# A change to a kernel

A Trainium2 kernel in raw Bass. Each change is traced through the code before it is run; then its result is given, and at the end why.

## The inputs

From the reference program:

~~~python
D_MODEL = 1024
BATCH = 1
SEQ = 256
DEPTH = 2
N_MIXERS = 3
NORM_EPS = 1e-6
ROPE_THETA = 500000.0
NEG_INF = -1e30
POS_OFFSET_MAX = 4096
DILATED_PAIRS = ((128, 1), (512, 4), (2048, 16))
A_GROUPS = len(DILATED_PAIRS)
A_HEAD_DIM = 128
A_HEADS = D_MODEL // A_HEAD_DIM
ROT_DIM = A_HEAD_DIM // 4
B_HEAD_DIM = 64
B_HEADS = D_MODEL // B_HEAD_DIM
B_DECAY_LORA = 64
B_ICLR_LORA = 64
B_GATE_LORA = 128
B_N_MU = 8
B_DECAY_SCALE = math.exp(-0.5)
B_GN_EPS = 64e-5
C_HEADS = D_MODEL // 64
C_Q_LORA = 384
C_KV_LORA = 128
C_NOPE = 64
C_ROPE = ROT_DIM
C_V = 64
Q_BLOCK = 128
D_FF = 2816
N_EXPERTS = 8
TOP_K = 2
D_FF_EXPERT = 3584
kernel_name = "hybrid_dilated_rwkv7_mla_moe_encoder"
~~~

The reference program's inputs, by name, type and shape:

~~~text
x: float32 [1, 256, 1024]
positions: int32 [1, 256]
ln_mix: float32 [2, 1024]
ln_ffn: float32 [2, 1024]
a_wqkv: float32 [1, 1024, 9216]
a_qk_norm: float32 [1, 2, 3, 128]
a_wo: float32 [1, 1024, 1024]
b_mu: float32 [1, 8, 1024]
b_wrkv: float32 [1, 3, 1024, 1024]
b_w0: float32 [1, 2, 1024]
b_w1: float32 [1, 2, 1024, 64]
b_w2: float32 [1, 2, 64, 1024]
b_a0: float32 [1, 2, 1024]
b_a1: float32 [1, 2, 1024, 64]
b_a2: float32 [1, 2, 64, 1024]
b_g1: float32 [1, 1024, 128]
b_g2: float32 [1, 128, 1024]
b_kk: float32 [1, 1024]
b_ka: float32 [1, 1024]
b_rk: float32 [1, 1024]
b_lnx: float32 [1, 2, 1024]
b_wo: float32 [1, 1024, 1024]
c_wa: float32 [0, 1024, 544]
c_qa_norm: float32 [0, 384]
c_kva_norm: float32 [0, 128]
c_wq_b: float32 [0, 384, 1536]
c_wkv_b: float32 [0, 128, 2048]
c_qk_norm: float32 [0, 2, 96]
c_wo: float32 [0, 1024, 1024]
f_w13: float32 [1, 1024, 5632]
f_w2: float32 [1, 2816, 1024]
m_router: float32 [1, 1024, 8]
m_w13: float32 [1, 8, 1024, 7168]
m_w2: float32 [1, 8, 3584, 1024]
~~~

## The kernel

This version passes the check below. Parts that the changes do not touch are left out, as marked.

~~~python
import collections
import math
from contextlib import ExitStack
import numpy as np
import concourse.bass as bass
from concourse import mybir
F32 = mybir.dt.float32
I32 = mybir.dt.int32
ALU = mybir.AluOpType
ACT = mybir.ActivationFunctionType
AX = mybir.AxisListType.X
P = 128
D = 1024
S = 256
T = S // P
KB = D // P
# ... lines 17 to 23 left out
FFE = 3584
EXPERTS = 8
RH = 64
RQ = 256
NQ = D // RQ
RHD = D // RH
COLS = (slice(0, RH), slice(RH, P))
QUADS = tuple(slice(32 * a, 32 * a + 32) for a in range(4))
# ... lines 32 to 35 left out
SLOT = 4096
WORDS = 57040
UPS = 3 * (FFE // 512)
R = 6
RQ_SLOTS = 4
# ... lines 41 to 43 left out
U_QKV = 18
U_AWO = 2
U_FF = 17
FF_UPS = FF // 256
FF_DOWNS = U_FF - FF_UPS
DOWN_BANK = {"P3": 0, "P1": 1, "P2": 3, "P4": 4, "P6": 5, "P5": 6, "P7": 7}
U_RKV = 6
U_BWO = 2
U_DENSE = U_QKV + U_AWO + U_FF + U_RKV + U_BWO
U_EXPERT = 21
GE = FFE // 256
CAP = 96
OVER = 6
LIGHT = 64
RANK_AT = (0, 4, 1, 5, 2, 6, 3, 7)
IS_LIGHT = tuple(r >= 4 for r in RANK_AT)
# ... lines 60 to 66 stand in the diff
C_TRI = C_FREQ + 16
C_TIE = C_TRI + 8 * P
C_HALF = C_TIE + 64
C_ROW = C_HALF + 2
C_CEN = C_ROW + P
C_RANK = C_CEN + 4 * P
C_ROOM = C_RANK + EXPERTS
C_FORCE = C_ROOM + 2 * EXPERTS
C_ALL = C_FORCE + EXPERTS
U16, UOFF, L16, LOFF, UI, US, LI, LS = range(8)
def constants():
# ... lines 78 to 92 left out
    for n, m in enumerate([(r < q) & same, (r < q) & ~same, (r > q) & same, (r > q) & ~same, r <= q, r < q, r >= q, r > q]):
# ... lines 94 to 99 left out
    first, last = (i < P // 2)[:, None].astype(np.float32), (i >= P // 2)[:, None].astype(np.float32)
    for n, m in enumerate([(r <= q) - first, (r < q) - first, (r >= q) - last, (r > q) - last]):
# ... lines 102 to 106 left out
class Steps:
    def __init__(self, eng, sem):
        self.eng, self.sem, self.n = eng, sem, 0
    def link(self, ins):
        self.n += 1
        ins.then_inc(self.sem, 1)
        self.eng.wait_ge(self.sem, self.n)
def expert_plan(first):
    order, u = [], first
    for g in range(GE):
# ... lines 117 to 119 left out
    order.append(("down", GE // 2 - 1, u))
    return order
def build(nc, x_in, xp_in, pos_in, const_in, mask_in, vec_in, rows_in, qk_rows, qk_cols, wqkv, awo, wrkv, w0, w1, w2, a0, a1, a2,
          g1, g2, bwo, fw13, fw2, router, mw13, mw2, out):
    ctx = ExitStack()
    with ctx:
        arena = ctx.enter_context(nc.sbuf_tensor("arena", [P, WORDS], F32))
        ps = ctx.enter_context(nc.psum_tensor("ps", [P, 8, 512], F32))
        def sem(name):
            return ctx.enter_context(nc.semaphore(name))
        class Region:
            def __init__(self, at, end):
                self.at, self.end = at, end
            def take(self, *shape, parts=P):
# ... lines 134 to 136 left out
                assert self.at <= self.end, (self.at, self.end)
# ... lines 138 to 143 left out
        ring = [fixed.take(SLOT) for _ in range(R)]
        x = fixed.take(T, D)
# ... lines 146 to 161 left out
        attn = m.take(T, D)
# ... lines 163 to 172 left out
        m = Region(RQ_SLOTS * SLOT, R * SLOT)
# ... lines 174 to 176 left out
        assert m.take(KB, S).offset == hT.offset
# ... lines 178 to 187 left out
        xn = m.take(T, D)
# ... lines 189 to 212 left out
        yb = m.take(D)
        assert m.at <= WORDS - 3 * SLOT
        m = Region(WORDS - 3 * SLOT, WORDS)
        dense_slot, late_slot, tenth = (m.take(SLOT) for _ in range(3))
        LATE_AT = m.at - 2 * SLOT
        m = Region(union, WORDS)
        ring += [late_slot, m.take(SLOT), dense_slot, tenth]
        m = Region(union, WORDS)
        rkv = m.take(3, T, D)
# ... lines 222 to 238 left out
        ff_room = [[m.take(SLOT // 4) for _ in range(3)] for _ in range(2)]
# ... lines 240 to 280 left out
        assert m.at <= LATE_AT
# ... lines 282 to 285 left out
        m = Region(after_pads + 6 * KB * S + 6 * KB * LORA, WORDS - SLOT)
        par_l = m.take(4, RQ, parts=LORA + 1)
        lent12 = Region(SLOT, 3 * SLOT)
# ... lines 289 to 296 left out
        lent = Region(3 * SLOT, 5 * SLOT)
# ... lines 298 to 303 left out
        lent = Region(5 * SLOT, R * SLOT)
# ... lines 305 to 307 left out
        lent = Region(0, SLOT)
        zl = [[lent.take(4, P) for _ in range(2)] for _ in range(2)]
        lent = Region(0, SLOT)
# ... lines 311 to 323 left out
        slot_full = [sem(f"slot_full{i}") for i in range(R + 4)]
        in_x = [sem("in_x0"), sem("in_x1")]
        in_const, in_vec, in_small, in_mask, out_done = sem("in_ident"), sem("in_vec"), sem("in_small"), sem("in_mask"), sem("out_done")
# ... lines 327 to 329 left out
        tables, qkgain = sem("tables"), sem("qkgain")
        proj_ready, proj_taken = sem("proj_ready"), sem("proj_taken")
        sums_ok, copied, combined = sem("operand_sums_ok"), sem("copied"), sem("combined")
        sq_ready, ms_ready, rt_ready, turned_in, rope_ready = (sem(n) for n in ("sq_ready", "ms_ready", "rt_ready", "ff_rows_turned_in", "rope_ready"))
        qkT_ps, qkT_sb = sem("qkT_ps"), sem("qkT_sb")
        sc_ps, masked, maxed, prob_rdy, pT_ps, pT_sb, o_ps, o_sb = (sem(n) for n in ("sc_ps", "masked", "maxed", "prob_rdy", "pT_ps", "pT_sb", "o_ps", "o_sb"))
        oT_ps, oT_sb = sem("oT_ps"), sem("oT_sb")
        wo_ps, x_done = sem("wo_ps"), sem("x_done")
        turned_ps, sg_sb, hid_sb, dn_ps, dn_taken = (sem(n) for n in ("ff_rows_turned", "sg_sb", "hid_sb", "dn_ps", "dn_taken"))
        lg_ps, lg_soft = sem("lg_ps"), sem("lg_shifted_then_exp")
# ... lines 340 to 347 stand in the diff
        gate_ps, gn_last, db_ready = (sem(n) for n in ("gate_ps", "gn_ms_then_rt", "db_ready"))
        in_par = sem("in_par")
        in_rowA = [sem("in_rowA0"), sem("in_rowA1")]
        in_rowB = [sem("in_rowB0"), sem("in_rowB1")]
        class Pair:
            def __init__(self, name):
                self.ps, self.sb = sem(name + "_ps"), sem(name + "_sb")
        def chain(q, late, d):
            return q * 4 + late * 2 + d + 1
# ... lines 357 to 376 left out
        def copy_of(n, name):
            if name == "first":
# ... lines 379 to 394 left out
        def ff_copy(i, name):
            if name == "first":
# ... lines 397 to 402 left out
        def down_sum(j, name):
            first = FF_S0 + 4 * FF_UPS + 8 * j
            order = ("T1", "T3", "T2", "T4", "S1", "S3", "S2", "S4")
            return first + order.index(name) + 1
# ... lines 407 to 425 left out
        for n in range(U_BWO):
            free[u0 + n] = (wo_ps, 7 + n)
        MOE0 = U_DENSE
        H_DONE = (16, 32, 48, 64)
        MOE_END = MOE0 + EXPERTS * U_EXPERT
        plans = [expert_plan(MOE0 + n * U_EXPERT) for n in range(EXPERTS)]
        slot_in_turn = [u % RQ_SLOTS if u < U_QKV else u % R for u in range(MOE0)]
        in_line = collections.deque((9, 3, 4, 5, 0, 6, 8, 1, 2, 7))
        for u in range(MOE0, MOE_END):
# ... lines 435 to 444 stand in the diff
            return ring[slot_of(u)]
        def quarter(u, i, j):
            return unit(u).rearrange("p (k n) -> p k n", n=512)[:, 4 * i:4 * i + 4, 256 * j:256 * j + 256]
        def tokens_of(t, i):
            return hT[:, 4 * i:4 * i + 4, t * P:(t + 1) * P]
        def down_quarter(j, i, n):
            h = down_blocks(j)
            return unit(DN0 + j)[:, 0:2 * h * D].rearrange("p (k n) -> p k n", n=D)[:, h * i:h * i + h, 512 * n:512 * n + 512]
        for n, plan in enumerate(plans):
            for kind, g, u in plan:
                if kind == "down":
                    free[u] = (down_ps, n * (GE // 2) + g + 1)
                elif IS_LIGHT[n]:
                    free[u] = (up_ps, RUNS0[n] + g + 1)
# ... lines 459 to 464 stand in the diff
            return stat[:, 2 + t:3 + t]
        def qk_tile(n, t):
            return n // 9 * 12 + n % 9 // 3 * 4 + n % 3 * 2 + t
        def tile_half(n, t, half):
            if n % 3 < 2:
                return qn[:, n % 3, t].rearrange("p h d -> p (h d)")[:, 256 * half:256 * half + 256]
            return v[:, t, n % 9 // 3, 256 * half:256 * half + 256]
        @block.sync
        def _(sp):
            def halves(u, dst, src):
                for a, b in zip(dst, src):
                    sp.dma_start(a, b).then_inc(slot_full[slot_of(u)], 16)
            def square(u, w):
                s = unit(u).rearrange("p (k n) -> p k n", n=512)
                w = w.rearrange("(k p) n -> p k n", p=P)
                halves(u, (s[:, 0:4], s[:, 4:8]), (w[:, 0:4], w[:, 4:8]))
            def ff_unit(kind, u, w13, wd, ff, rows=512):
                if kind == "up":
                    s = unit(u).rearrange("p (k n) -> p k n", n=512)
                    halves(u, (s[:, :, 0:256], s[:, :, 256:512]), w13)
                else:
                    n = rows // P
                    s = unit(u)[:, 0:n * D].rearrange("p (k n) -> p k n", n=D)
                    halves(u, (s[:, 0:n // 2], s[:, n // 2:n]), (wd[:, 0:n // 2], wd[:, n // 2:n]))
# ... lines 489 to 501 left out
            for u in range(U_QKV):
# ... lines 503 to 509 left out
                col = (kind * GROUPS + g) * D + hg * 512
                wait_free(u)
                if u == 0:
                    s, w = unit(u).rearrange("p (k n) -> p k n", n=512), wqkv[:, col:col + 512].rearrange("(k p) n -> p k n", p=P)
                    sp.dma_start(s[:, 0:4], w[:, 0:4]).then_inc(in_half, 16)
                    halves(u, (s[:, 4:6], s[:, 6:8]), (w[:, 4:6], w[:, 6:8]))
# ... lines 516 to 529 left out
            def lora_params(q):
                c = q * RQ
                for j, (wj, w_bias) in enumerate(((w2[0], w0[0]), (w2[1], w0[1]), (a2[0], a0[0]), (a2[1], a0[1]))):
                    sp.dma_start(par_l[0:LORA, j], wj[:, c:c + RQ]).then_inc(in_par, 16)
                    sp.dma_start(par_l[LORA:LORA + 1, j], w_bias[c:c + RQ].unsqueeze(0)).then_inc(in_par, 16)
            sp.wait_ge(x_done, 4)
            for j, w in enumerate((w1[0], w1[1], a1[0], a1[1])):
                sp.dma_start(lw1[:, j], w.rearrange("(k p) n -> p k n", p=P)).then_inc(in_lora, 16)
            sp.dma_start(lg1, g1.rearrange("(k p) n -> p k n", p=P)).then_inc(in_lora, 16)
            lora_params(0)
            for n in range(U_RKV):
                wait_free(RKV0 + n)
                square(RKV0 + n, wrkv[n // 2, :, (n % 2) * 512:(n % 2 + 1) * 512])
            def expert_unit(u, e):
# ... lines 544 to 549 stand in the diff
            def key_rows(q):
                sp.dma_start(rowsA[q % 2], rows_in[0:3, q * RQ:(q + 1) * RQ].partition_broadcast(P)).then_inc(in_rowA[q % 2], 16)
            def gate_params(q):
                sp.dma_start(par_g[q % 2], g2[:, q * RQ:(q + 1) * RQ]).then_inc(in_rowB[q % 2], 16)
                sp.dma_start(rowsB[q % 2], rows_in[3:5, q * RQ:(q + 1) * RQ].partition_broadcast(P)).then_inc(in_rowB[q % 2], 16)
            def diagonal_blocks(q):
                sp.wait_ge(X.sb, 4 * (q + 1))
                if q:
                    sp.wait_ge(lane_in, 32 * q)
                for b in range(8):
                    c = slice(b * BLK, (b + 1) * BLK)
# ... lines 561 to 564 left out
                for half, dst in ((slice(0, RH), lin), (slice(RH, P), lin_x)):
                    sp.dma_start(dst[half].rearrange("p i k -> p (i k)"), xd.rearrange("m b i k -> (m b) (i k)")[half]).then_inc(lane_in, 16)
# ... lines 567 to 575 left out
                for b in range(8):
                    c = slice(b * BLK, (b + 1) * BLK)
# ... lines 578 to 606 left out
            def first_free(u):
                slot = slot_of(u)
# ... lines 609 to 617 left out
                    sp.wait_ge(lg_ps, T)
            e = 0
            for u in range(MOE0, MOE_END):
                n, at = (u - MOE0) // U_EXPERT, (u - MOE0) % U_EXPERT
                if n and at == 0:
                    sp.wait_ge(order_ok, 1)
                    e = sp.value_load(expert_no[0:1, n:n + 1], min_val=0, max_val=EXPERTS - 1)
                if u < MOE0 + R + 4:
                    first_free(u)
# ... lines 627 to 639 stand in the diff
                            s, c = freed[u - MOE_END - R]
                            if s is up_ps:
                                sp.wait_ge(s, j * UPS + (RUNS0[FULL] + c))
                            else:
# ... lines 644 to 652 stand in the diff
            def run(o, pairs, **kw):
                for n, (a, b) in enumerate(pairs):
                    last = mm(o, a, b, start=(n == 0), stop=(n == len(pairs) - 1))
                return last
            def by_halves(o, pairs):
                for n, (a, b) in enumerate(pairs):
                    for c in COLS:
                        last = mm(o[c], a[:, c], b, start=(n == 0), stop=(n == len(pairs) - 1))
                return last
# ... lines 662 to 686 left out
            def out_products(t, n, ks):
                w = unit(U_QKV + n).rearrange("p (k n) -> p k n", n=512)
# ... lines 689 to 704 left out
            def ff_first_unit(between):
                arrived(pe, FF0)
                w = unit(FF0).rearrange("p (k n) -> p k n", n=512)
# ... lines 708 to 721 left out
            def ff_up(i):
# ... lines 723 to 728 left out
                pe.wait_ge(copied, ff_copy(i, "first"))
# ... lines 730 to 789 left out
            for hg in range(HG):
# ... lines 791 to 804 left out
                def first_unit():
                    w = unit(0).rearrange("p (k n) -> p k n", n=512)
                    for half in range(2):
                        if half:
# ... lines 809 to 811 left out
                        for t in range(T):
                            for k in range(4 * half, 4 * half + 4):
                                pe.wait_ge(rms_h, KB * t + max(k + 1, 2))
                                last = mm(ps[:, 2 * t, :], hT[:, k, t * P:(t + 1) * P], w[:, k, :], start=(k == 0), stop=(k == KB - 1))
                            if half:
# ... lines 817 to 827 left out
                def product_s2(n):
                    pe.wait_ge(copied, copy_of(n, "first"))
# ... lines 830 to 892 left out
                def scores(j):
# ... lines 894 to 897 left out
                    q = slice(t * P, (t + 1) * P)
# ... lines 899 to 903 left out
                for j in range(8):
# ... lines 905 to 917 left out
                    hc = slice(h * HEAD, (h + 1) * HEAD)
# ... lines 919 to 938 left out
            for k in range(KB):
                pe.wait_ge(mix_ready, k + 1)
                for n in range(2):
                    w = unit(RKV0 + n).rearrange("p (k n) -> p k n", n=512)
# ... lines 943 to 947 left out
            for bank in range(2):
                pe.wait_ge(mix_ready, (2 * bank + 3) * KB)
                for k in range(KB):
                    for a, r in enumerate(COLS):
# ... lines 952 to 957 left out
            def project(c):
# ... lines 959 to 962 left out
                w = unit(RKV0 + 2 * j + n).rearrange("p (k n) -> p k n", n=512)
# ... lines 964 to 993 left out
            def operands(q, i):
# ... lines 995 to 1001 left out
                for done, bank, first, second in ((tA, b, o["E"][:, t, 1], o["E"][:, t, 0]), (tB, b + 1, o["inv"][:, t], o["kt"][:, t])):
                    for pr in range(2):
                        c = slice(pr * P, (pr + 1) * P)
                        pe.transpose(ps[:, bank, (2 * pr) * P:(2 * pr + 1) * P], first[:, c], ident)
                        last = pe.transpose(ps[:, bank, (2 * pr + 1) * P:(2 * pr + 2) * P], second[:, c], ident)
                    last.then_inc(done.ps, 1)
            def system(q, i):
# ... lines 1009 to 1012 left out
                for h in range(4):
                    r, pr = slice(h % 2 * RH, h % 2 * RH + RH), h // 2
                    last = run(ps[:, b + h % 2, pr * P:(pr + 1) * P], [(ar[r, pr, 0, :], bk[i][r, pr, 0, :])])
                last.then_inc(X.ps, 1)
            def pairings(q, i):
# ... lines 1018 to 1020 left out
                for pr in range(2):
                    for f in range(2):
                        r = slice(f * RH, f * RH + RH)
# ... lines 1024 to 1027 left out
                for pr in range(2):
                    for f in range(2):
                        r = slice(f * RH, f * RH + RH)
# ... lines 1031 to 1033 left out
            def add_y(t, h, lhsT, rhs, first=False, last=False):
                at = t * RQ + h * RH
                for c in COLS:
                    ins = mm(ps[c, 4, at:at + RH], lhsT[:, c], rhs, start=first, stop=last, skip_group_check=True)
                return ins
            def values(q, i):
# ... lines 1040 to 1049 left out
                for h in range(4):
                    add_y(t, h, gm23[i % 2][1][:, h, :], value(q, t, h), first=(i == 0 and h == 0))
# ... lines 1052 to 1061 left out
            def chain_of(q, late):
                turn = [16 * late]
                def four(done, of, by, width=P, rows=slice(0, P)):
                    bank = 5 + turn[0] % 3
                    turn[0] += 1
                    for h in range(4):
                        o = ps[rows, bank, h * width:(h + 1) * width]
                        product = by_halves if width == RH and rows == slice(0, P) else run
# ... lines 1070 to 1075 left out
            def head_turn(q):
# ... lines 1077 to 1120 left out
                late_rows = (slice(RH, P), slice(0, RH))
# ... lines 1122 to 1156 left out
                for d in range(2):
                    pe.wait_ge(ke_ok[d], 2 * (q + 1))
                    k = keb[q % 2][d]
                    for h in range(4):
                        r, c = slice(h % 2 * RH, h % 2 * RH + RH), slice(h * RH, (h + 1) * RH)
# ... lines 1162 to 1190 left out
                for d in range(2):
                    need(z5, 1, d)
                    for h in range(4):
                        r, at = slice(h % 2 * RH, h % 2 * RH + RH), d * S + h // 2 * P
# ... lines 1195 to 1238 left out
            w = [unit(BWO0 + n).rearrange("p (k n) -> p k n", n=512) for n in range(2)]
# ... lines 1240 to 1277 left out
            def gather_half(b, half, width, back=None):
                if half and back is not None:
                    pe.wait_ge(pickT_sb, back)
                for k in range(4):
                    f = (4 * half + k) * P
                    last = run(ps[:, (7, 4)[half], k * P:k * P + width], [(xn[:, t, f:f + P], pick[:, b, t, 0:width]) for t in range(T)])
                last.then_inc(picked_ps, 1)
            def scatter(results, b, back, width):
                pe.wait_ge(y_sb, results)
                pe.wait_ge(pickT_sb, back)
                for k in range(4):
                    t, h = k // 2, k % 2
# ... lines 1290 to 1297 stand in the diff
                    return last
                def down_quarters(g, w, first, end):
                    for k in range(4):
                        for a, r in enumerate(QUADS):
                            last = mm(ps[r, 6, 0:256], hidT[:, g % 2, k, 64:CAP], w[:, k, a * 256:(a + 1) * 256],
                                      start=(first and k == 0), stop=(end and k == 3), skip_group_check=True)
                    return last
                pair = []
# ... lines 1306 to 1312 stand in the diff
                        if p >= 2:
                            pe.wait_ge(hide_sb, runs + (per * (p - 2) + g % 2 + 1))
                        for k in range(KB):
                            if g == 0 and k % 4 == 0:
                                pe.wait_ge(picked_sb, c * 2 + (k // 4 - 1))
                            for a, r in enumerate(COLS):
                                last = mm(ps[r, g % 4, 0:256], picked[:, b, k, 0:64], w[:, k, a * 256:(a + 1) * 256], start=(k == 0), stop=(k == KB - 1))
                        last.then_inc(up_ps, 1)
                        pair.append(w)
                        if g % 2 and not light:
                            if p >= 2:
                                pe.wait_ge(hide_sb, runs + (3 * (p - 2) + 3))
                            if between is not None:
                                bank_back(n, p)
                            for k in range(KB):
                                for a, r in enumerate(QUADS):
                                    last = mm(ps[r, (7, 4)[p % 2], 0:256], picked[:, b, k, 64:CAP], pair[a % 2][:, k, a // 2 * 256:a // 2 * 256 + 256],
                                              start=(k == 0), stop=(k == KB - 1))
                            last.then_inc(up_ps, 1)
                        if g % 2:
                            pair = []
                            if between is not None:
                                between(p)
                    else:
                        w = unit(u).rearrange("p (k n) -> p k n", n=D)
                        first, end = g == 0, g == GE // 2 - 1
                        pe.wait_ge(hidT_sb, n * (GE // 2) + (g + 1))
# ... lines 1340 to 1346 stand in the diff
                        else:
                            down_quarters(g, w, first, end)
                            down_halves(g, w, first, end).then_inc(down_ps, 1)
            pe.wait_ge(rms_xn, 6)
            pe.wait_ge(pick_ok, 2)
            gather_half(0, 0, CAP)
            gather_half(0, 1, CAP)
            def bank_back(n, p):
                if p == 0 and n:
                    pe.wait_ge(back_sb, 4 * (n - 1))
                elif p in (4, 5) and n + 1 < EXPERTS:
                    pe.wait_ge(picked_sb, 2 * (n + 1) + (p - 3))
                elif p and n:
                    pe.wait_ge(back_sb, 4 * (n - 1) + (1, 2, 3, None, None, 4)[p - 1])
            def side_work(n, p):
                if p and not IS_LIGHT[n]:
                    pe.wait_ge(hide_sb, RUNS0[n] + 3 * (p - 1) + 3)
                if p in (0, 1, 2, 5) and n:
                    k, e = (0, 1, 2, None, None, 3)[p], n - 1
                    if k == 0:
                        pe.wait_ge(y_sb, RESULTS0[n])
                        pe.wait_ge(pickT_sb, n)
                    elif k == 2:
                        pe.wait_ge(back_sb, 4 * e + 1)
                    elif k == 3 and n + 1 < EXPERTS:
                        pe.wait_ge(picked_sb, 2 * (n + 1) + 1)
                    elif k == 3:
                        pe.wait_ge(back_sb, 4 * e + 2)
                    t, h = k // 2, k % 2
                    run(ps[:, (4, 7)[p % 2], :], [(pickT[0:ROOM[e], e % 2, t, :], yb[0:ROOM[e], h * 512:(h + 1) * 512])]).then_inc(back_ps, 1)
                elif p in (3, 4) and n + 1 < EXPERTS:
                    if p == 3:
                        pe.wait_ge(pick_ok, 2 * (n + 2))
                    if n:
                        pe.wait_ge(back_sb, 4 * (n - 1) + (p - 1))
# ... lines 1382 to 1385 left out
            def one_expert(n, before_last=None):
                expert(n, RUNS0[n], RESULTS0[n], IS_LIGHT[n], n + 1, n % 2, plans[n], lambda u: arrived(pe, u), before_last, lambda p: side_work(n, p))
            def last_turned():
                pe.wait_ge(back_sb, RETURNED - 5)
# ... lines 1390 to 1393 left out
            pe.wait_ge(back_sb, RETURNED - 4)
            pe.wait_ge(pickT_sb, EXPERTS)
            pe.wait_ge(hide_sb, RUNS0[FULL])
            for k, bank in enumerate((4, 7, 0, 1)):
                t, h = k // 2, k % 2
                mm(ps[:, bank, :], ident, x[:, t, h * 512:(h + 1) * 512], start=True, stop=False)
            pe.wait_ge(y_sb, RESULTS0[FULL])
            for k, bank in enumerate((4, 7, 0, 1)):
                t, h = k // 2, k % 2
                mm(ps[:, bank, :], pickT[0:ROOM[-1], 1, t, :], yb[0:ROOM[-1], h * 512:(h + 1) * 512], start=False, stop=True).then_inc(back_ps, 1)
            pe.wait_ge(order_ok, 2)
            many = pe.value_load(over_i[0:1, 0:1], min_val=0, max_val=OVER)
            with pe.Fori(0, OVER) as j:
                with pe.If(j < many):
# ... lines 1408 to 1414 stand in the diff
                    expert(n, j * UPS + RUNS0[FULL], j * 2 + RESULTS0[FULL], False, n + 1, 0, over_plan, landed)
                    scatter(j * 2 + (RESULTS0[FULL] + 2), 0, j + (EXPERTS + 1), CAP)
        @block.scalar
        def _(act):
            act.dma_start(const[:, 0:C_TRI], const_in[:, 0:C_TRI]).then_inc(in_const, 16)
            act.dma_start(vec, vec_in).then_inc(in_vec, 16)
            act.dma_start(pos_i, pos_in).then_inc(in_small, 16)
            act.dma_start(qkc, qk_cols).then_inc(in_small, 16)
            act.dma_start(qkr, qk_rows.partition_broadcast(P)).then_inc(in_small, 16)
# ... lines 1424 to 1435 left out
            def heads_in(b):
                act.wait_ge(oT_ps, b + 1)
                for f in range(2):
                    last = act.activation(oT[:, 2 * b + f, :].rearrange("p (l q r) -> p r q l", q=4, r=4),
                                          ps[:, TURN_BANK[b], f * S:(f + 1) * S].rearrange("p (r q l) -> p r q l", r=4, q=4), ACT.Copy)
# ... lines 1441 to 1445 left out
            for hg in range(HG):
                def move(n, t):
                    kind, g = n % 3, n % 9 // 3
                    if kind < 2 and n >= hg * 9:
                        c = qk_tile(n, t)
                        act.wait_ge(qkT_ps, c + 1)
                        act.activation((qT, kT)[kind][:, g, :, t * P:(t + 1) * P],
                                       ps[:, 2 + c % 2, :].rearrange("p (h n) -> p h n", h=4), ACT.Copy,
# ... lines 1454 to 1465 left out
                def copy_first(n):
# ... lines 1467 to 1469 left out
                    act.activation(first_sum, ps[:, n % 2, 0:256], ACT.Copy, scale=x_scale(0)).then_inc(copied, 1)
                def copy_mid(n):
                    act.wait_ge(proj_ready, product(n, "S2"))
                    act.activation(mid_sum, ps[:, n % 2, 0:256], ACT.Copy, scale=x_scale(1)).then_inc(copied, 1)
                def copy_late(n):
                    act.wait_ge(proj_ready, product(n, "S1"))
                    act.activation(late_sum, ps[:, n % 2, 0:256], ACT.Copy, scale=x_scale(1)).then_inc(copied, 1)
                def copy_out(n):
                    act.wait_ge(proj_ready, product(n, "S4"))
                    act.activation(tile_half(n, 0, 1), ps[:, n % 2, 0:256], ACT.Copy, scale=x_scale(0)).then_inc(copied, 1)
# ... lines 1480 to 1483 left out
                for n in range(hg * 10, hg * 9 + 9):
                    if n == 0:
                        for t in range(T):
                            act.wait_ge(proj_ready, t + 1)
                            act.wait_ge(rms_rt, t + 1)
                            act.activation(qn[:, 0, t].rearrange("p h d -> p (h d)"), ps[:, 2 * t, :], ACT.Copy, scale=x_scale(t)).then_inc(copied, 1)
# ... lines 1490 to 1518 left out
                for j in range(8):
# ... lines 1520 to 1523 left out
                    act.activation(pT[:, c % 2].rearrange("p a b -> p (a b)"), ps[:, 2, :], ACT.Copy).then_inc(pT_sb, 1)
# ... lines 1525 to 1536 left out
            def ff_copied(dst, bank, count):
                act.wait_ge(proj_ready, count)
                act.activation(dst, ps[:, bank, 0:256], ACT.Copy).then_inc(copied, 1)
# ... lines 1540 to 1543 left out
            def ff_turned_in(i):
                act.wait_ge(turned_ps, i + 1)
                act.activation(hid_rows(i).rearrange("p f s -> p (f s)"), ps[:, 2 + i % 2, :], ACT.Copy).then_inc(turned_in, 1)
# ... lines 1547 to 1566 left out
            act.activation(down_first, ps[:, DOWN_BANK["P1"], :], ACT.Copy).then_inc(copied, 1)
            def mix_gain(t):
                for k in range(KB):
                    if k % 2 == 0:
                        act.wait_ge(rms_tp, 16 + 4 * t + k // 2 + 1)
                    act.activation(hR[:, k, t * P:(t + 1) * P], ps[:, k // 2, k % 2 * S + t * P:k % 2 * S + (t + 1) * P], ACT.Copy,
# ... lines 1573 to 1576 left out
            act.activation(xn2[:, 1, 512:D], x[:, 1, 512:D], ACT.Square, accum_out=stat[:, 56:57]).then_inc(half_ss, 1)
# ... lines 1578 to 1581 left out
            def project_out(c):
                act.wait_ge(rkv_ps, c + 1)
                bank = 4 + c if c < 4 else 6 + c % 2
                act.activation(rkv[:, c // 4, c % 2, (c // 2 % 2) * 512:(c // 2 % 2 + 1) * 512], ps[:, bank, :], ACT.Copy).then_inc(rkv_sb, 1)
            for c in range(4):
                project_out(c)
            for j in range(5):
                act.wait_ge(mix_ps, j + 1)
                rows = COLS[j % 2] if j < 4 else slice(0, P)
                dst = loraT[(0, 2, 1, 3)[j]][0:LORA, :] if j < 4 else sgT
                f = (ACT.Tanh, ACT.Copy, ACT.Tanh, ACT.Copy, ACT.Sigmoid)[j]
# ... lines 1593 to 1595 left out
            def gates_out(q, d):
# ... lines 1597 to 1600 left out
                for n, name in enumerate(("sig", "a")):
# ... lines 1602 to 1612 left out
            def operands_out(q, i):
                b = 2 * (i % 2)
                act.wait_ge(tA.ps, at_set(q, i))
                act.activation(ar_of(q, i).rearrange("p a b c -> p (a b c)"), ps[:, b, :], ACT.Copy).then_inc(tA.sb, 1)
                act.wait_ge(tB.ps, at_set(q, i))
                act.activation(bk[i].rearrange("p a b c -> p (a b c)"), ps[:, b + 1, :], ACT.Copy).then_inc(tB.sb, 1)
            def system_out(q, i):
# ... lines 1620 to 1623 left out
                act.activation(Xs[:, m0:m0 + 4, :].rearrange("p (a f) n -> p a f n", f=2),
                               ps[:, b:b + 2, 0:S].rearrange("p f (a n) -> p a f n", a=2), ACT.Copy).then_inc(X.sb, 1)
            def values_out(q, i):
# ... lines 1627 to 1629 left out
                act.activation(z0l[d][:, :, 0:RH] if i % 2 else z0e[d], src, ACT.Copy).then_inc(z0.sb, 1)
            def late_keys(q, d):
# ... lines 1632 to 1634 left out
                act.activation(z0l[d][:, :, RH:P], dirs[d]["E"][:, 1 - d, 1, :].rearrange("p (h n) -> p h n", h=4), ACT.Copy).then_inc(al_sb, 1)
            def head_turn(q):
                nq = q + 1 if q + 1 < NQ else None
                at = [0]
                def out_of(s, late, d, dst, width=P):
                    bank = 5 + at[0] % 3
                    at[0] += 1
                    if s:
                        act.wait_ge(s.ps, chain(q, late, d))
                        act.activation(dst.rearrange("p a b -> p (a b)"), ps[:, bank, 0:4 * width], ACT.Copy).then_inc(s.sb, 1)
# ... lines 1645 to 1686 left out
                act.activation(gate.rearrange("p t n -> p (t n)"), ps[:, 5 + 27 % 3, :], ACT.Copy).then_inc(gate_sb, 1)
# ... lines 1688 to 1719 left out
            for b in range(4):
# ... lines 1721 to 1724 left out
                act.activation(moT[:, 2 * b:2 * b + 2, :].rearrange("p a s -> p (a s)"), ps[:, b, :], ACT.Copy).then_inc(oT_sb, 1)
            rms_squares(3, d_b.rearrange("p k s -> p (k s)")[:, 0:D], (x_done, 6, 8))
            for t in range(T):
                act.wait_ge(rms_rt, 6 + t + 1)
                act.activation(xn[:, t, :], x[:, t, :], ACT.Copy, scale=stat[:, 14 + t:15 + t]).then_inc(rms_xn, 1)
            act.wait_ge(lg_soft, 1)
            act.activation(logits.rearrange("p a b -> p (a b)"), logits.rearrange("p a b -> p (a b)"), ACT.Exp).then_inc(lg_soft, 1)
            def pickT_out(c, b):
                act.wait_ge(pickT_ps, c)
                act.activation(pickT[:, b].rearrange("p t n -> p (t n)"), ps[:, 4, 0:S], ACT.Copy).then_inc(pickT_sb, 1)
            def expert(n, runs, light, before_last=None):
                per = 2 if light else 3
                for j in range(per * (GE // 2)):
                    p = j // per
                    bank = (2 * p % 4, (2 * p + 1) % 4, (7, 4)[p % 2])[j % per]
                    act.wait_ge(up_ps, runs + (j + 1))
                    if j >= 2:
                        act.wait_ge(hide_sb, runs + (j - 1))
                    act.activation(sg_e[RH:P, j % 2, :], ps[0:RH, bank, 0:256], ACT.Silu).then_inc(sge_sb, 1)
                if before_last:
# ... lines 1745 to 1761 stand in the diff
                with act.If(j < many):
                    pickT_out(j + (EXPERTS + 1), 0)
                    expert(j + EXPERTS, j * UPS + RUNS0[FULL], False)
        @block.vector
        def _(dve):
            steps = Steps(dve, dve_step)
            link = steps.link
            def attend(hg, j, c):
                h, t = j // 2, j % 2
# ... lines 1771 to 1776 left out
            def rms_scale(n, t, xn):
                dve.wait_ge(rms_ss, n * T + t + 1)
                c = 4 * n + t
                dve.tensor_scalar(stat[:, c:c + 1], stat[:, c:c + 1], 1.0 / D, EPS, ALU.mult, ALU.add).then_inc(rms_ms, 1)
# ... lines 1781 to 1801 left out
            for t in range(T):
                dve.wait_ge(rms_ss, t + 1)
                dve.tensor_scalar(stat[:, t:t + 1], stat[:, t:t + 1], 1.0 / D, EPS, ALU.mult, ALU.add).then_inc(rms_ms, 1)
# ... lines 1805 to 1860 left out
            first, second = (tokens_of(0, i) for i in range(2))
            link(dve.tensor_tensor(tok_sums[0], tokens_of(1, 0), tokens_of(1, 1), ALU.add))
            link(dve.tensor_tensor(tok_sums[1], tok_sums[0], first, ALU.subtract))
            dve.tensor_tensor(tok_sums[2], first, tokens_of(1, 0), ALU.subtract).then_inc(sums_ok, 1)
# ... lines 1865 to 2029 left out
            def add_product(t, h, src, done=None):
                c = slice(h * 512, (h + 1) * 512)
                ins = dve.tensor_tensor(x[:, t, c], x[:, t, c], src, ALU.add)
                if done is None:
# ... lines 2034 to 2057 left out
            link(dve.tensor_scalar(stat[:, 57:58], stat[:, 56:57], 1.0 / D, EPS, ALU.mult, ALU.add))
# ... lines 2059 to 2061 left out
            dve.tensor_scalar(stat[:, 9:10], stat[:, 9:10], 1.0 / D, stat[:, 57:58], ALU.mult, ALU.add).then_inc(rms_ms, 1)
# ... lines 2063 to 2071 left out
            for j, (mu, src, dst) in enumerate(MIXES):
# ... lines 2073 to 2153 left out
            def head_turn(q):
# ... lines 2155 to 2161 left out
                def step_u(n, late, d, a):
                    width, r = P if late else RH, (slice(RH, P), slice(0, RH))[d]
# ... lines 2164 to 2166 left out
                def chain_step(s, n, late):
                    for d in range(2):
                        z = zl[d] if late else ze[d]
                        if s is z2:
                            dve.wait_ge(z1.sb, chain(q, late, d))
                            step(s, n + d, late, d, z[1], z[0])
                        elif s is z3:
# ... lines 2174 to 2198 left out
                for d in range(2):
                    for f in range(2):
                        r = slice(f * RH, f * RH + RH)
# ... lines 2202 to 2273 left out
            def choose(b, where, used=None, weight=None):
                if used is not None:
                    dve.wait_ge(picked_ps, used)
                for t in range(T):
                    if weight is None:
# ... lines 2279 to 2284 left out
            dve.memset(yb[:, 0:512], 0.0).then_inc(y_sb, 1)
            dve.memset(yb[:, 512:D], 0.0).then_inc(y_sb, 1)
# ... lines 2287 to 2294 left out
            def mean_square(t):
                dve.wait_ge(rms_ss, 6 + t + 1)
                dve.tensor_scalar(stat[:, 12 + t:13 + t], stat[:, 12 + t:13 + t], 1.0 / D, EPS, ALU.mult, ALU.add).then_inc(rms_ms, 1)
# ... lines 2298 to 2379 left out
            def gain_of(half, width):
                return vec[:, 3 * KB + 4 * half:3 * KB + 4 * half + 4].unsqueeze(2).broadcast_to([P, 4, width])
            def picked_half(c, b, half, width):
                dve.wait_ge(picked_ps, c * 2 + (half - 1))
                dve.tensor_tensor(picked[:, b, 4 * half:4 * half + 4, 0:width], ps[:, (7, 4)[half], :].rearrange("p (k n) -> p k n", k=4)[:, :, 0:width],
                                  gain_of(half, width), ALU.mult).then_inc(picked_sb, 1)
            def picked_out(c, b, width):
                for half in range(2):
                    picked_half(c, b, half, width)
            def piece_back(e, k):
                t, h = k // 2, k % 2
                cols = slice(h * 512, (h + 1) * 512)
                dve.wait_ge(back_ps, 4 * e + k + 1)
                if e:
                    dve.wait_ge(back_sb, 4 * (e - 1) + k + 1)
                dve.scalar_tensor_tensor(x[:, t, cols], ps[:, (4, 7)[k % 2], :], comb[:, t, e + 1:e + 2], x[:, t, cols], ALU.mult, ALU.add).then_inc(back_sb, 1)
            def add_back(c, weight):
                for n in range(4):
                    t, h = n // 2, n % 2
                    cols = slice(h * 512, (h + 1) * 512)
                    dve.wait_ge(back_ps, c * 4 + (n - 3))
                    dve.scalar_tensor_tensor(x[:, t, cols], ps[:, (4, 7, 0, 1)[n], :], weight(t), x[:, t, cols], ALU.mult, ALU.add).then_inc(back_sb, 1)
# ... lines 2402 to 2418 left out
            def expert(n, runs, light, side=None):
                per = 2 if light else 3
                for p in range(GE // 2):
                    for i in range(per):
                        j = per * p + i
                        bank = (2 * p % 4, (2 * p + 1) % 4, (7, 4)[p % 2])[i]
                        dve.wait_ge(sge_sb, runs + (j + 1))
                        dve.tensor_tensor(hid_e[RH:P, p % 2, i, :], sg_e[RH:P, j % 2, :], ps[RH:P, bank, 0:256], ALU.mult).then_inc(hide_sb, 1)
                        if i == 1:
                            dve.wait_ge(hide_sb, runs + (j + 1))
                            if p >= 2:
                                dve.wait_ge(down_ps, n * (GE // 2) + (p - 1))
                            last = first_turned(p)
                            if light:
                                last.then_inc(hidT_sb, 1)
                        elif i == 2:
                            dve.wait_ge(hide_sb, runs + (j + 1))
                            last_turned(p).then_inc(hidT_sb, 1)
                    if side is not None:
# ... lines 2438 to 2440 left out
                dve.wait_ge(down_ps, n * (GE // 2) + GE // 2)
                dve.wait_ge(back_ps, n * 4)
                for a, r in enumerate(QUADS):
                    last = dve.tensor_copy(yb[RH:CAP, a * 256:(a + 1) * 256], ps[r, 6, 0:256])
                last.then_inc(y_sb, 1)
# ... lines 2446 to 2451 left out
                            dve.wait_ge(pickT_ps, n)
                        choose((n + 1) % 2, lambda t: place[:, t, n + 1:n + 2])
                    elif p in (3, 4):
                        picked_half(n + 2, (n + 1) % 2, p - 3, ROOM[n + 1])
                elif p == 3:
                    choose(1, lambda t: place[:, t, n:n + 1], None, lambda t: comb[:, t, n + 1:n + 2])
                if n == 1 and p == 5:
                    overflow_list()
            picked_out(1, 0, CAP)
# ... lines 2461 to 2466 stand in the diff
                with dve.If(j < many):
                    e = dve.value_load(over_i[0:1, bass.ds(j + 1, 1)], min_val=0, max_val=2 * EXPERTS - 1)
                    choose(0, lambda t: place2[:, t, bass.ds(e, 1)], j * 2 + 2 * EXPERTS)
# ... lines 2470 to 2476 stand in the diff
            n_step = 0
            def link(ins):
                nonlocal n_step
                n_step += 1
                ins.then_inc(pool_step, 1)
                pool.wait_ge(pool_step, n_step)
            def rms_power(n):
                for t in range(T):
                    pool.wait_ge(rms_ms, n * T + t + 1)
# ... lines 2486 to 2571 left out
            def group_norm(q):
                y, row, qs = y_sum, rowsB[q % 2], slice(q * RQ, (q + 1) * RQ)
# ... lines 2574 to 2602 left out
def kernel(**inputs):
# ... lines 2604 to 2609 left out
    given = {
        "x": a["x"][0],
        "xp": a["x"][0].reshape(16, 4, 4, D).transpose(2, 1, 0, 3).reshape(S, D),
# ... lines 2613 to 2623 left out
        "mw13": a["m_w13"][0].reshape(EXPERTS, KB, P, 2, GE, 256).transpose(0, 4, 2, 1, 3, 5).reshape(EXPERTS, GE, P, SLOT),
        "mw2": a["m_w2"][0].reshape(EXPERTS, GE // 2, 4, P, D).transpose(0, 1, 3, 2, 4).reshape(EXPERTS, GE // 2, P, SLOT),
# ... lines 2626 to 2629 left out
    out = nc.dram_tensor("out", (S, D), F32, kind="ExternalOutput").ap()
    build(nc, *args, out)
    r = run_bass_kernel_spmd(nc, [given], core_ids=[0])
    return r.results[0]["out"].reshape(1, S, D)
~~~

## The check

Each version is built for the chip and then run in the instruction-level simulator with its race detector on. The run must end, and the outputs must be finite and agree with the reference within bounds. A version can fail by a data race, a semaphore race, a deadlock, NaN or inf, wrong values, a read of memory that it has not written, or a refusal by the build. The simulator fills memory that was never written with NaN and refuses most reads of bytes that still belong to an earlier tile. The race detector takes semaphore waits and drains, with what follows from them, as order. Queue order serves between TensorE's matmuls and transposes, except in the row-tile case below; on another engine it does not order a compute instruction's write after an earlier compute instruction's read, whatever the distance. It also counts as data races, when nothing orders them, two engines on one PSUM bank and 32-partition quadrant, reads included; two matmuls from different row tiles of one tiling mode into one bank and quadrant; and two Pool instructions in which different Q7 cores both read or both write the same 16 partitions, the cores being counted from each operand's start partition. A wait on an engine's compute instruction covers its earlier compute instructions. Most reads of SBUF or PSUM bytes last written under another tensor's name are refused, padding included.

## Change 1, to the kernel above

~~~diff
--- before.py
+++ after.py
@@ -60,7 +60,8 @@
 ROOM = tuple(LIGHT if a else CAP for a in IS_LIGHT)
 RUNS_AT = tuple((2 if a else 3) * (GE // 2) for a in IS_LIGHT)
 RUNS0 = tuple(sum(RUNS_AT[:n]) for n in range(EXPERTS + 1))
-RESULTS0 = tuple(2 + sum(1 if a else 2 for a in IS_LIGHT[:n]) for n in range(EXPERTS + 1))
+RESULTS0 = tuple(2 + sum(1 if a and e < EXPERTS - 1 else 2 for e, a in enumerate(IS_LIGHT[:n])) for n in range(EXPERTS + 1))
+assert IS_LIGHT[-1]
 FULL = EXPERTS
 C_ID = 0
 C_FREQ = C_ID + P
@@ -340,8 +341,8 @@
         chosen_ok, place_ps, order_ok = (sem(n) for n in ("chosen_ok", "place_then_total_ps", "expert_order_then_overflow_ok"))
         x_turned = sem("x_turned")
         pick_ok, pickT_ps, pickT_sb, picked_ps, picked_sb = (sem(n) for n in ("pick_ok", "pickT_ps", "pickT_sb", "picked_ps", "picked_sb"))
-        up_ps, sge_sb, hide_sb, hidT_sb, down_ps, y_sb, back_ps, back_sb = (
-            sem(n) for n in ("up_ps", "sge_sb", "hide_sb", "hidT_sb", "down_ps", "result_sb", "back_ps", "back_sb"))
+        up_ps, sge_sb, hide_sb, hidT_sb, down_ps, y_sb, back_ps, back_sb, last_sb = (
+            sem(n) for n in ("up_ps", "sge_sb", "hide_sb", "hidT_sb", "down_ps", "result_sb", "back_ps", "back_sb", "last_sb"))
         in_lora, mix_ready, mix_ps, mix_sb, pad_ok = (sem(n) for n in ("in_lora", "mix_ready", "mix_ps", "mix_sb", "pad_ok"))
         rkv_ps, rkv_sb = sem("rkv_ps"), sem("rkv_sb")
         head_done = sem("head_done")
@@ -435,10 +436,13 @@
             slot_in_turn.append(in_line[0])
             in_line.rotate(-1)
         slot_in_turn += [v % R for v in range(U_EXPERT)]
-        filled = [sum(32 if v < MOE0 else 16 for v in range(u + 1) if slot_in_turn[v] == r) for u, r in enumerate(slot_in_turn)]
+        in_halves = [u < MOE0 or u == MOE_END - 1 for u in range(MOE_END + U_EXPERT)]
+        filled = [sum(32 if in_halves[v] else 16 for v in range(u + 1) if slot_in_turn[v] == r) for u, r in enumerate(slot_in_turn)]
         before_it = [max((v for v in range(u) if slot_in_turn[v] == r), default=None) for u, r in enumerate(slot_in_turn)]
         def arrived(eng, u):
             eng.wait_ge(slot_full[slot_of(u)], filled[u])
+        def half_arrived(eng, u):
+            eng.wait_ge(slot_full[slot_of(u)], filled[u] - 16)
         def slot_of(u):
             return slot_in_turn[u]
         def unit(u):
@@ -459,6 +463,7 @@
                 else:
                     free[u] = (up_ps, RUNS0[n] + 3 * (g // 2) + 3)
         RETURNED = 4 * EXPERTS
+        ADDED = RETURNED - 2
         over_plan = expert_plan(MOE_END)
         over_uses = [slot_in_turn[MOE_END:].count(r) for r in range(R)]
         def x_scale(t):
@@ -544,6 +549,10 @@
                 kind, g, _ = plans[(u - MOE0) // U_EXPERT][(u - MOE0) % U_EXPERT]
                 tiled_unit(u, (mw13 if kind == "up" else mw2)[bass.ds(e, 1), g])
             def tiled_unit(u, w):
+                if in_halves[u]:
+                    w, half = w.rearrange("o p n -> p (o n)"), SLOT // 2
+                    halves(u, (unit(u)[:, 0:half], unit(u)[:, half:]), (w[:, 0:half], w[:, half:]))
+                    return
                 sp.dma_start(unit(u), w.rearrange("o p n -> p (o n)")).then_inc(slot_full[slot_of(u)], 16)
             xd = nc.dram_tensor("xd", (16, 8, BLK, BLK), F32).ap()
             td = nc.dram_tensor("td", (16, 8, BLK, BLK), F32).ap()
@@ -627,13 +636,16 @@
                 else:
                     sp.wait_ge(*free[before_it[u]])
                 expert_unit(u, e)
+            for h in range(2):
+                sp.wait_ge(last_sb, h + 1)
+                sp.dma_start(out[P:S, h * 512:(h + 1) * 512], x[:, 1, h * 512:(h + 1) * 512]).then_inc(out_done, 16)
             sp.wait_ge(order_ok, 2)
             many = sp.value_load(over_i[0:1, 0:1], min_val=0, max_val=OVER)
             with sp.Fori(0, OVER) as j:
                 with sp.If(j < many):
                     e = sp.value_load(over_i[0:1, bass.ds(j + (OVER + 1), 1)], min_val=0, max_val=EXPERTS - 1)
                     sp.wait_ge(down_ps, j * (GE // 2) + EXPERTS * GE // 2)
-                    sp.wait_ge(out_done, j * 32 + 32)
+                    sp.wait_ge(out_done, j * 32 + 64)
                     freed = [(up_ps, 3 * (n // 2) + 3) if kind == "up" else (down_ps, n + 1) for kind, n, _ in over_plan]
                     for kind, n, u in over_plan:
                         if u >= MOE_END + R:
@@ -644,9 +656,9 @@
                                 sp.wait_ge(s, j * (GE // 2) + (EXPERTS * (GE // 2) + c))
                         tiled_unit(u, (mw13 if kind == "up" else mw2)[bass.ds(e, 1), n])
                     for t in range(T):
-                        sp.wait_ge(back_sb, j * 4 + (RETURNED + 2 * t + 2))
+                        sp.wait_ge(back_sb, j * 4 + (ADDED + 2 * t + 2))
                         sp.dma_start(out[t * P:(t + 1) * P, :], x[:, t, :]).then_inc(out_done, 16)
-            sp.wait_ge(out_done, 32)
+            sp.wait_ge(out_done, 64)
         @block.tensor
         def _(pe):
             mm = pe.matmul
@@ -1290,8 +1302,10 @@
                     run(ps[:, (4, 7, 0, 1)[k], :], [(pickT[0:width, b, t, :], yb[0:width, h * 512:(h + 1) * 512])]).then_inc(back_ps, 1)
             def expert(n, runs, results, light, c, b, plan, landed, before_last=None, between=None):
                 per = 2 if light else 3
-                def down_halves(g, w, first, end):
+                def down_halves(g, w, first, end, rest=None):
                     for k in range(4):
+                        if k == 2 and rest is not None:
+                            rest()
                         for a, r in enumerate(COLS):
                             last = mm(ps[r, 5, :], hidT[:, g % 2, k, 0:64], w[:, k, a * 512:(a + 1) * 512],
                                       start=(first and k == 0), stop=(end and k == 3), skip_group_check=True)
@@ -1306,7 +1320,11 @@
                 for kind, g, u in plan:
                     if kind == "down" and g == GE // 2 - 1 and before_last:
                         before_last()
-                    landed(u)
+                    by_half = n is EXPERTS - 1 and u == MOE_END - 1
+                    if by_half:
+                        half_arrived(pe, u)
+                    else:
+                        landed(u)
                     if kind == "up":
                         w = unit(u).rearrange("p (k n) -> p k n", n=512)
                         p = g // 2
@@ -1340,7 +1358,7 @@
                         if first:
                             pe.wait_ge(y_sb, results)
                         if light:
-                            down_halves(g, w, first, end).then_inc(down_ps, 1)
+                            down_halves(g, w, first, end, (lambda: landed(u)) if by_half else None).then_inc(down_ps, 1)
                         elif end:
                             down_halves(g, w, first, end)
                             down_quarters(g, w, first, end).then_inc(down_ps, 1)
@@ -1408,7 +1426,8 @@
                     def landed(u):
                         pe.wait_ge(slot_full[slot_of(u)], j * (16 * over_uses[slot_of(u)]) + filled[u])
                     n = j + EXPERTS
-                    pe.wait_ge(back_sb, j * 4 + RETURNED)
+                    pe.wait_ge(last_sb, 2)
+                    pe.wait_ge(back_sb, j * 4 + ADDED)
                     pick_transposes(n + 1, 0, j + (EXPERTS + 2))
                     gather_half(0, 0, CAP)
                     gather_half(0, 1, CAP, j + (EXPERTS + 1))
@@ -1745,17 +1764,17 @@
                     before_last()
                 act.wait_ge(down_ps, n * (GE // 2) + GE // 2)
                 act.wait_ge(back_ps, n * 4)
-                for a, r in enumerate(COLS):
+                for a, r in enumerate(COLS[:1] if n is EXPERTS - 1 else COLS):
                     last = act.activation(yb[0:RH, a * 512:(a + 1) * 512], ps[r, 5, :], ACT.Copy)
                 last.then_inc(y_sb, 1)
             for n in range(EXPERTS):
                 expert(n, RUNS0[n], IS_LIGHT[n], lambda: pickT_out(n + 1, n % 2))
-            for t in range(T):
-                for h in range(2):
-                    act.wait_ge(back_ps, RETURNED - 4 + 2 * t + h + 1)
-                    act.activation(x[:, t, h * 512:(h + 1) * 512], ps[:, ((4, 7), (0, 1))[t][h], :], ACT.Copy).then_inc(back_sb, 1)
-                act.wait_ge(back_sb, RETURNED - 4 + 2 * t + 2)
-                act.dma_start(out[t * P:(t + 1) * P, :], x[:, t, :]).then_inc(out_done, 16)
+            for h in range(2):
+                cols = slice(h * 512, (h + 1) * 512)
+                act.wait_ge(back_ps, RETURNED - 4 + h + 1)
+                act.activation(x[:, 0, cols], ps[:, (4, 7)[h], :], ACT.Copy).then_inc(back_sb, 1)
+                act.wait_ge(back_sb, ADDED - 2 + h + 1)
+                act.dma_start(out[0:P, cols], x[:, 0, cols]).then_inc(out_done, 16)
             act.wait_ge(order_ok, 2)
             many = act.value_load(over_i[0:1, 0:1], min_val=0, max_val=OVER)
             with act.Fori(0, OVER) as j:
@@ -2461,6 +2480,12 @@
             turns()
             for n in range(EXPERTS):
                 expert(n, RUNS0[n], IS_LIGHT[n], side_work)
+            dve.wait_ge(down_ps, EXPERTS * (GE // 2))
+            dve.wait_ge(back_ps, RETURNED - 4)
+            dve.tensor_copy(yb[0:RH, 512:D], ps[COLS[1], 5, :]).then_inc(y_sb, 1)
+            for h in range(2):
+                dve.wait_ge(back_ps, RETURNED - 2 + h + 1)
+                dve.tensor_copy(x[:, 1, h * 512:(h + 1) * 512], ps[:, h, :]).then_inc(last_sb, 1)
             dve.wait_ge(order_ok, 2)
             many = dve.value_load(over_i[0:1, 0:1], min_val=0, max_val=OVER)
             with dve.Fori(0, OVER) as j:
@@ -2470,7 +2495,7 @@
                     picked_out(j + (EXPERTS + 1), 0, CAP)
                     expert(j + EXPERTS, j * UPS + RUNS0[FULL], False)
                     add_back(j + (EXPERTS + 1), lambda t: comb[:, t, bass.ds(e + 1, 1)])
-                    dve.wait_ge(out_done, j * 32 + 64)
+                    dve.wait_ge(out_done, j * 32 + 96)
                     dve.memset(over_f, 0.0)
         @block.gpsimd
         def _(pool):
~~~

### Trace

1. The hunks in order.
   - `RESULTS0`: the last light expert counts 2; an assert is added.
   - `last_sb`: new semaphore.
   - `in_halves`, `filled`, `half_arrived`: unit MOE_END-1 counts 32 on its `slot_full`.
   - `ADDED = RETURNED - 2`.
   - `tiled_unit`: that unit goes as two DMAs into its ring slot.
   - SP tail: two stores of `x[:, 1]` halves after `last_sb`; `out_done` thresholds 32 to 64; `back_sb` from `ADDED`.
   - PE: `down_halves` gets `rest`; `by_half` selects `half_arrived` (bank 5); the overflow waits on `last_sb` and `ADDED`.
   - ACT: copies only `COLS[:1]` of bank 5 for expert 7; returns only `x[:, 0]` (banks 4, 7), in two stores.
   - DVE: copies the other half of bank 5 into `yb[0:RH, 512:D]`, and banks 0, 1 into `x[:, 1]`; `out_done` threshold 64 to 96.

2. Result counts. `RANK_AT` makes experts 1, 3, 5, 7 light, so the assert holds. Increments per expert are 2, 1, 2, 1, 2, 1, 2, then 2 for expert 7. `RESULTS0` is 2, 4, 5, 7, 8, 10, 11, 13, 15. Expert 7 starts at 13, ACT adds one and DVE adds one: 15. The two may come in either order, but the printed waits ask 13 or 15, never 14. Overflow trip j waits for 15+2j and 17+2j, matching two increments per trip.

3. Does `n is EXPERTS - 1` pick the right trip? In the static loops n is the small integer 7, the same object in CPython. In the overflow n is `j + EXPERTS`, an expression, so the test is false and ACT copies both columns there. That closes.

4. Bank 5 drained by two engines. ACT reads `ps[0:64, 5, :]`, quadrants 0 and 1; DVE reads `ps[64:128, 5, :]`, quadrants 2 and 3. The Trainium skill's PSUM page lets different quadrants of one bank be accessed together. Both wait `down_ps` 56 (GE is 14, so 8*7). DVE's write to `yb[0:64, 512:1024]` waits `back_ps` 28, after expert 6's last return matmul has read yb. The final matmuls wait `y_sb` 15. fp32 in and out is legal for DVE. No conflict.

5. The final return. PE waits `back_sb` 28 and `hide_sb`, writes banks 4, 7, 0, 1 with identity products of x, then adds the pick products and raises `back_ps` to 29..32. ACT waits 29 and 30, copies banks 4 and 7, raises `back_sb` to 29 and 30, and waits 28+h+1, so 29 and 30, before each store. DVE waits 31 and 32, copies banks 0 and 1, and raises `last_sb` to 1 and 2; SP waits those before storing. All identity reads of x precede the first `back_ps` increment in PE order, so overwriting x is safe. The four banks are disjoint between the two readers.

6. Overflow thresholds. `out_done` totals four stores, 64. Trip 0 has SP wait 64; its two stores bring 96, and DVE waits 96; trip 1 has SP wait 96. `back_sb` is 30 before the overflow; trip 0 adds 4, SP waits 32 and 34, and trip 1's PE waits 34. Banks 7 and 4 are rewritten after `back_sb` 30, banks 0 and 1 after `last_sb` 2. DVE's `add_back` on x lies behind the weights that SP loads after `out_done` 64, through `slot_full` and PE, so the stores' reads of x are over. The final wait on 64 asks for the full total of the four stores. These counts agree.

7. The slot of the split unit. It is number 167 of the expert units, and 167 mod 10 is 7; the line `(9, 3, 4, 5, 0, 6, 8, 1, 2, 7)` gives slot 1. `filled` for it adds 32, and later overflow units in slot 1 are counted on top of that, 16 each. `tiled_unit` sends columns 0:2048 and 2048:4096 of the slot. `w` is viewed with n=1024, so k = 0, 1 lie in the first half and k = 2, 3 in the second. `rest()` is called at k == 2. The data split matches the waits in number.

8. Does the half wait prove that the first half landed? `halves` does `sp.dma_start(a, b).then_inc(slot_full[slot_of(u)], 16)` twice, back to back, with no wait between, both on `slot_full[1]`. Let F be `filled` for this unit; before it the count is F-32. `half_arrived` waits F-16. Either DMA alone can supply that 16, and so can a mixture: for example 8 engine increments from the first and 8 from the second. The Trainium skill's DMA page says that a DMA on the SP queue runs over up to 16 engines finishing independently, that completion is not FIFO per issuing engine, and that two DMAs in flight sharing one semaphore let such a wait pass early.

9. Does anything else order the first DMA before the matmuls for k = 0, 1? PE next waits `hidT_sb`, raised by DVE from hidden data, unrelated to this load. `landed(u)` comes only at k == 2, after the reads. No other semaphore carries the first half. The contrast stands in the code: unit 0, whose first half is consumed early, sends that half with `.then_inc(in_half, 16)`, a separate semaphore, and the other two pieces on `slot_full`. So the suspicion holds: F-16 can be met by the wrong DMA's increments.

10. Remaining places. SP's tail stands after all expert loads, so waiting on `last_sb` starves no load; no cycle appears. `before_last()` still runs ahead of the half wait. DVE's copies follow expert 7's light tail; part of that tail is left out, but the added lines carry their own waits.

11. Weighing. Counts, banks and drains close, the fp32 values would be right when the first DMA lands first, and no hang is seen. The fault is the wait at F-16 on a semaphore that two unordered DMAs raise, executed in every run. A detector would name it as a wait that different increments can meet; the consequent unordered read of slot 1 by PE is the second way it could be reported. A semaphore race is forecast, with some doubt over whether two loads on one queue are taken as ordered.

Verdict before the run: it fails with a semaphore race (chance of passing: 14 in 100).

### Result

The version failed with a semaphore race.

~~~text
SemaphoreRace: PE (I-9793) waits for semaphore $101 slot_full1 >= 592, which can be met by SP (I-1351) (incremented it to 592) and also by SP (I-1356) (incremented it to 608): on hardware the wait may pass after either.
~~~

## Trying a fix

Steps 8 and 9 found it: `slot_full1 >= 592` is `half_arrived`'s `filled[u] - 16`, and I-1351 and I-1356 are the split unit's two loads, ending at 592 and 608. The first half needs its own semaphore; `filled` then counts 16 for this unit.

~~~diff
--- before.py
+++ after.py
@@ -342,6 +342,6 @@
         x_turned = sem("x_turned")
         pick_ok, pickT_ps, pickT_sb, picked_ps, picked_sb = (sem(n) for n in ("pick_ok", "pickT_ps", "pickT_sb", "picked_ps", "picked_sb"))
-        up_ps, sge_sb, hide_sb, hidT_sb, down_ps, y_sb, back_ps, back_sb, last_sb = (
-            sem(n) for n in ("up_ps", "sge_sb", "hide_sb", "hidT_sb", "down_ps", "result_sb", "back_ps", "back_sb", "last_sb"))
+        up_ps, sge_sb, hide_sb, hidT_sb, down_ps, y_sb, back_ps, back_sb, last_sb, last_half = (
+            sem(n) for n in ("up_ps", "sge_sb", "hide_sb", "hidT_sb", "down_ps", "result_sb", "back_ps", "back_sb", "last_sb", "last_half"))
         in_lora, mix_ready, mix_ps, mix_sb, pad_ok = (sem(n) for n in ("in_lora", "mix_ready", "mix_ps", "mix_sb", "pad_ok"))
         rkv_ps, rkv_sb = sem("rkv_ps"), sem("rkv_sb")
@@ -437,11 +437,10 @@
             in_line.rotate(-1)
         slot_in_turn += [v % R for v in range(U_EXPERT)]
-        in_halves = [u < MOE0 or u == MOE_END - 1 for u in range(MOE_END + U_EXPERT)]
-        filled = [sum(32 if in_halves[v] else 16 for v in range(u + 1) if slot_in_turn[v] == r) for u, r in enumerate(slot_in_turn)]
+        filled = [sum(32 if v < MOE0 else 16 for v in range(u + 1) if slot_in_turn[v] == r) for u, r in enumerate(slot_in_turn)]
         before_it = [max((v for v in range(u) if slot_in_turn[v] == r), default=None) for u, r in enumerate(slot_in_turn)]
         def arrived(eng, u):
             eng.wait_ge(slot_full[slot_of(u)], filled[u])
         def half_arrived(eng, u):
-            eng.wait_ge(slot_full[slot_of(u)], filled[u] - 16)
+            eng.wait_ge(last_half, 16)
         def slot_of(u):
             return slot_in_turn[u]
@@ -550,7 +549,8 @@
                 tiled_unit(u, (mw13 if kind == "up" else mw2)[bass.ds(e, 1), g])
             def tiled_unit(u, w):
-                if in_halves[u]:
+                if u == MOE_END - 1:
                     w, half = w.rearrange("o p n -> p (o n)"), SLOT // 2
-                    halves(u, (unit(u)[:, 0:half], unit(u)[:, half:]), (w[:, 0:half], w[:, half:]))
+                    sp.dma_start(unit(u)[:, 0:half], w[:, 0:half]).then_inc(last_half, 16)
+                    sp.dma_start(unit(u)[:, half:], w[:, half:]).then_inc(slot_full[slot_of(u)], 16)
                     return
                 sp.dma_start(unit(u), w.rearrange("o p n -> p (o n)")).then_inc(slot_full[slot_of(u)], 16)
~~~

Only the first load raises `last_half`, so 16 proves its columns landed before k = 0, 1; `landed(u)` then waits for 592 on `slot_full1`, now raised by the second load alone. Overflow counts in slot 1 fall by 16 through `filled` on both sides. One more semaphore is taken, whose total rests partly on left-out lines. The main risk is a fault in the rearranged tail that the first message hid; its printed waits and banks agree. Chance of passing: 86 in 100.

The patched version passed the check.

The run confirms that the added semaphore removes the race and that no other fault the check can see lay behind it; the patched version was not run on a chip. The patch cures the fault: the first wait has one producer, the second counts the other load. It keeps the split and the early start on k = 0, 1, and adds no order beyond that. The parameters of `half_arrived` now only choose the engine; `u` is unused.

## Why change 1 failed

The deciding rule comes from the message and the Trainium skill's DMA page: a wait part-way up a semaphore shared by two DMAs in flight can pass on the later one's increments, or on a mixture. Before the change this unit was one DMA, and `landed(u)` waited for its full count before any read. A run on a chip could read stale weights: the page reports stale partitions measured on trn2 in this pattern.

The trace in hindsight. Step 8 decided it, and step 9 closed the other ways out and pointed to the remedy with `in_half`. Slot 1 from step 7 is confirmed by the message. The doubt left in step 11, whether two loads on one queue count as ordered, is settled for this wait: the checker does not take the increments of these two loads on `slot_full1` so. Step 10 rested partly on left-out lines of expert 7's tail, and the patched version's pass bears it out as far as the check sees. The trace named no second fault, and none showed.

To carry over. When one load is split so that its first part can be consumed early, check that no other DMA's increment can meet the partial wait. An increment that the wait does not count is safe if it is ordered after the wait, or after the increments that the wait counts. Where neither holds, as with two loads issued back to back, a semaphore of its own for the first part removes the race. A threshold part-way up a semaphore shared by two DMAs in flight does not say which has landed.
